# A change to a kernel

A Trainium2 kernel in Tile. Each change is traced through the code before it is run; then its result is given, and at the end why.

## The inputs

From the reference program:

~~~python
D_MODEL = 1024
BATCH = 1
SEQ = 256
DEPTH = 1
M_HEADS = 4
M_HEAD_DIM = D_MODEL // (2 * M_HEADS)
M_CHUNK = 64
CONV_W = 4
A_HEADS = 8
A_KV_GROUPS = 2
A_HPG = A_HEADS // A_KV_GROUPS
A_HEAD_DIM = D_MODEL // (2 * A_HEADS)
CMP_BLOCK = 32
CMP_STRIDE = 16
SEL_BLOCK = 64
SEL_TOP_N = 16
WINDOW = 512
Q_BLOCK = 128
FORCED_BONUS = 1e3
NUM_BUCKETS = 32
MAX_DISTANCE = 128
N_EXPERTS = 32
TOP_K = 4
D_EXPERT = D_MODEL
SWIGLU_LIMIT = 7.0
SWIGLU_ALPHA = 1.702
EXPERT_ROWS = 128
EPS = 1e-6
D_MIX = M_HEADS * M_HEAD_DIM + A_HEADS * A_HEAD_DIM
SPLIT_SIZES = (
    M_HEADS * M_HEAD_DIM,
    M_HEADS * M_HEAD_DIM,
    M_HEADS * M_HEAD_DIM,
    M_HEADS * M_HEAD_DIM,
    M_HEADS,
    M_HEADS,
    A_HEADS * A_HEAD_DIM,
    A_KV_GROUPS * A_HEAD_DIM,
    A_KV_GROUPS * A_HEAD_DIM,
    A_KV_GROUPS * A_HEAD_DIM,
    A_KV_GROUPS * A_HEAD_DIM,
    A_KV_GROUPS * A_HEAD_DIM,
    A_KV_GROUPS * A_HEAD_DIM,
    A_HEADS * 3,
)
D_IN = sum(SPLIT_SIZES)
IDX_DIM = 64
def setup_inputs(seed=0):
    out = dict(first_inputs(seed))
    for name, value in second_inputs(seed + 1).items():
        if name != "x":
            out[name + "_2"] = value
    return out
def setup_inputs(seed=0):
    import zlib
    import numpy as np
    out = dict(_drawn_inputs(seed))
    spreads = {}
    factors = {'g_post_ffn': 4.075,
     'pos_cmp_k': 200.0,
     'b_router': 4.311,
     'b_up': 8.0,
     'b_down': 8.0,
     'ada_b_2': 8.0,
     'q_norm_g_2': 8.0,
     'k_norm_g_2': 8.0,
     'idx_k_ln_g_2': 83.279,
     'idx_k_ln_b_2': 200.0,
     'conv_b_2': 8.0,
     'd_skip_2': 5.772,
     'ssm_norm_g_2': 3.676,
     'a_log_2': 29.384}
    for name, (base, spread) in spreads.items():
        noise = np.random.default_rng([zlib.crc32(name.encode()), seed]).standard_normal(out[name].shape)
        drawn = base * np.exp(spread * noise) if base else spread * noise
        out[name] = jnp.asarray(drawn.astype(out[name].dtype))
    for name, factor in factors.items():
        out[name] = (out[name] * factor).astype(out[name].dtype)
    return out
~~~

## The kernel

This version passes the check below. Parts that the changes do not touch are left out, as marked.

~~~python
import numpy as np
from collections import deque
from contextlib import ExitStack
import concourse.bass as bass
import concourse.tile as tile
from concourse import mybir
F32 = mybir.dt.float32
F32R = mybir.dt.float32r
BF = mybir.dt.bfloat16
I32 = mybir.dt.int32
U32 = mybir.dt.uint32
AF = mybir.ActivationFunctionType
OP = mybir.AluOpType
AX = mybir.AxisListType
PSUM = bass.MemoryType.PSUM
# ... lines 16 to 18 left out
S, D = 256, 1024
# ... lines 20 to 126 left out
NE = 32
class Stream:
    def __init__(self, nc, loads):
        self.nc, self.loads = nc, loads
        self.free, self.tiles, self.next, self.until = deque(), {}, 0, {}
    def add(self, pool, tags, until=None):
# ... lines 133 to 135 left out
    def pump(self):
        while self.free and self.next < len(self.loads):
# ... lines 138 to 140 left out
            a, b, src = self.loads[self.next]
# ... lines 142 to 151 left out
class Flow:
# ... lines 153 to 156 left out
        self.pe, self.engines, self.bias = pe, engines, 0.0
# ... lines 158 to 187 left out
    def halves(self, parts, after=None):
# ... lines 189 to 227 left out
        while any(p is not None for p in self.pend):
# ... lines 229 to 231 left out
    def early(self, blocks, n, bias=0.0, between=None):
# ... lines 233 to 243 left out
        self.bias, b = bias, self.bias
        for w in got:
            w[1]()
        self.bias = b
# ... lines 248 to 250 left out
    def group(self, name, n, products, then, blocks, before=None):
# ... lines 252 to 256 left out
        for j, (parts, after) in enumerate(blocks):
# ... lines 258 to 261 left out
        def run():
            give = lambda: self.done.add(("g", name))
# ... lines 264 to 271 left out
def build(tc, A, out):
    nc = tc.nc
    ACT, SP = nc.scalar, nc.sync
    PE = Load(nc.tensor, PE_PRICES)
    V, G = (Load(e, p, lambda: PE.t) for e, p in ((nc.vector, DVE_PRICES), (nc.gpsimd, POOL_PRICES)))
    top = ExitStack()
    top.enter_context(tc.manual_schedule())
    con = top.enter_context(tc.tile_pool(name="con", bufs=1))
# ... lines 280 to 286 left out
    loads, at = [], {}
    def plan(name, ls):
        at[name] = range(len(loads), len(loads) + len(ls))
# ... lines 290 to 306 left out
        at[n] = []
# ... lines 308 to 424 left out
        V.tensor_scalar(sc, th, 0.5, None, op0=OP.mult)
# ... lines 426 to 441 left out
    def mod_out(t2, out, bias, nq):
        out, bias = (x.rearrange("p (q i) -> p i q", i=4) for x in (out, bias))
# ... lines 444 to 446 left out
    def row_of(out, col, tiles, back=None):
# ... lines 448 to 460 left out
    def norm_rows(xn, x, ss, pool, third=0):
# ... lines 462 to 566 left out
        V.tensor_tensor(ang, ang, nr, op=OP.add)
        V.tensor_scalar(cosin[:, :, 1], ang, PI, -PI, op0=OP.min, op1=OP.max)
        ACT.activation(cosin, cosin, AF.Sin)
    def block2(ss=None):
        bk = ExitStack()
        sb = bk.enter_context(tc.tile_pool(name="b2", bufs=1))
# ... lines 573 to 579 left out
        V.t = G.t = PE.t = 0.0
# ... lines 581 to 584 left out
        if ss is None:
            ss = T("ss4", [128, 2])
# ... lines 587 to 616 left out
        def idx_lane():
# ... lines 618 to 633 left out
            sq = T("kisq", [128, 2, 64])
# ... lines 635 to 711 left out
        def head_norm(t, h0, n, g):
            s2 = T("hn", [128, 2, n], bufs=2, tag=f"hn{n}")
            jk = [T("hjk", [128, 512], bufs=2) for _ in range(2)]
# ... lines 715 to 759 left out
        def att_heads():
            P, M, X = {}, {}, {}
# ... lines 762 to 824 left out
        def cb_lane():
            for q in range(4):
                p = PB("pcb")
                PE.matmul(p[:, 0:256], bcT[:, q, 0:128], bcT[:, 4 + q], start=True, stop=True)
                PE.matmul(p[:, 256:384], bcT[:, q, 128:256], bcT[:, 4 + q, 128:256], start=True, stop=True,
                          skip_group_check=True)
# ... lines 831 to 841 left out
        def xc_lane(g):
            for i in range(2):
# ... lines 844 to 847 left out
                V.tensor_tensor(xc[:, i, 512 * g:512 * g + 512].rearrange("p (h d) -> p h d", h=8),
                                p.rearrange("p (h d) -> p h d", h=8),
                                dt[:, i, 8 * g:8 * g + 8, None].to_broadcast([128, 8, 64]), op=OP.mult)
        def ssm_v(c):
            v = T("sv", [128, 2, 2, 2, 128], F32R, bufs=2)
            for i in range(2):
                G.tensor_tensor(v[:, i], ui[:, None, None, :].to_broadcast([128, 2, 2, 128]),
                                ahl[:, i, :, 2 * c:2 * c + 2, None].to_broadcast([128, 2, 2, 128]), op=OP.mult)
            return v
        def ssm_lane():
# ... lines 858 to 860 left out
            for c in range(16 + 2):
                if c < 16:
# ... lines 863 to 866 left out
                    for j in range(2):
                        PE.matmul(t1[:, 256:512], slr, ahl[:, 0, j, 2 * c:2 * c + 2, None].to_broadcast([128, 2, 128]),
                                  start=j == 0, stop=False, skip_group_check=True)
                        PE.matmul(t1[:, 256:512], onr, vc[:, 1, j].rearrange("p h l -> p (h l)"), start=False, stop=j == 1,
                                  skip_group_check=True)
# ... lines 872 to 879 left out
                if 0 < c < 17:
                    e = E.pop(c - 1)
                    t = Y[c - 1] = PB("pys")
                    for k in range(2):
                        h = 2 * (c - 1) + k
                        o = t[64 * k:64 * k + 64]
                        PE.matmul(o[:, 0:256], xc[:, 0, 64 * h:64 * h + 64], e[:, 0:2, k], start=True, stop=False,
                                  skip_group_check=True)
                        PE.matmul(o[:, 128:256], xc[:, 1, 64 * h:64 * h + 64], e[:, 2, k], start=False, stop=True,
                                  skip_group_check=True)
                yield
                if c < 16:
                    e = E[c]
                    V.tensor_tensor(e, e, cbm[:, c // 4, :, None, :].to_broadcast([128, 3, 2, 128]), op=OP.mult)
# ... lines 894 to 904 left out
        def za_lane(g):
            def f(t, free):
# ... lines 907 to 909 left out
                for c in range(2):
                    ACT.activation(th[c], t[c], AF.Tanh, scale=0.5)
# ... lines 912 to 919 left out
        def ga_lane(g):
            def f(t, free):
# ... lines 922 to 927 left out
                for c in range(2):
                    ACT.activation(v[c], t[c], AF.Tanh, scale=0.5)
# ... lines 930 to 947 left out
        def zs_lane(g):
            def f(t, free):
# ... lines 950 to 954 left out
                for c in range(2):
                    ACT.activation(th[c], t[c], AF.Tanh, scale=0.5)
# ... lines 957 to 962 left out
        def zs_mul(g, th):
# ... lines 964 to 968 left out
            for c in range(2):
                ACT.activation(th[c], v[c], AF.Square)
# ... lines 971 to 973 left out
            for a in range(2):
                for i in range(2):
                    PE.matmul(tq[:, i:i + 1], th[0][:, 256 * a + 128 * i:256 * a + 128 * i + 128], ones[:, 0:1],
                              start=a == 0 and i == 0, stop=a == 1, skip_group_check=True)
# ... lines 978 to 981 left out
            rsqrt(r, q, sb, G)
            yield 2
            lane("c", zs_norm(g, r))
        def zs_norm(g, r):
            tb = PA("prb")
            for i in range(2):
                PE.transpose(tb[:, 128 * i:128 * i + 128], r[:, i:i + 1].to_broadcast([128, 128]), ident)
# ... lines 989 to 996 left out
        def branch(name, src, n, ready, after=None):
            i0, m = at[name][0], len(at[name])
            t, yks = [], []
            def mm(k, m_, w):
# ... lines 1001 to 1005 left out
                for c in range(4):
                    cc = 4 * m_ + c
                    for n_, (wi, hi) in enumerate(PASS):
                        PE.matmul(t[cc // 2][:, 256 * (cc % 2):256 * (cc % 2) + 256], w[wi][:, 128 * c:128 * c + 128],
                                  yk[hi], start=k == 0 and n_ == 0 and cc % 2 == 0, stop=k == n - 1 and n_ == 2,
                                  skip_group_check=True)
                if after and k == n - 1 and m_ == 1:
                    after(t)
            for k in range(n):
                raw = ws.get(i0 + k // 2)
                ready(k)
                yk = cols(src[:, k], sb)
# ... lines 1018 to 1028 left out
        gg = T("gg3", [128, D], tag="cbm")
# ... lines 1030 to 1036 left out
        def merge(k):
# ... lines 1038 to 1040 left out
            ACT.copy(yk[0][:, k], u)
        def mm(k, m_, w):
            if k == 0:
                to.append([(PB if m_ else PA)("pout") for i in range(2)])
            for i in range(2):
                for n_, (wi, hi) in enumerate(PASS):
                    PE.matmul(to[m_][i], yk[hi][:, k, 128 * i:128 * i + 128], w[wi], start=k == 0 and n_ == 0,
                              stop=k == 7 and n_ == 2)
            if k == 7:
                sl = slice(512 * m_, 512 * m_ + 512)
                for i in range(2):
                    y = T("hjk", [128, 512], bufs=2)
                    V.tensor_tensor(y, to[m_][i], gg[:, sl], op=OP.mult)
                    (V if m_ and i else G).tensor_tensor(xt[:, i, sl], xt[:, i, sl], y, op=OP.add)
                    SP.dma_start(ov_[:, i, sl], xt[:, i, sl])
# ... lines 1056 to 1068 left out
    ar = big.enter_context(tc.tile_pool(name="ar", bufs=1))
    AR = lambda j, name, shape, dt=F32: ar.tile(shape, dt, name=name, tag=f"s{j}")
    LAST = at["idx"][0]
    give = lambda *js: ws.add(ar, [f"s{j}" for j in js], LAST)
# ... lines 1073 to 1076 left out
    sb = b1.enter_context(tc.tile_pool(name="b1", bufs=1))
# ... lines 1078 to 1085 left out
    TL = lambda name, shape, dt=F32, bufs=1, tag=None: sb.tile(shape, dt, name=name, tag=tag or name, bufs=bufs)
    T = lambda name, shape, dt=F32, bufs=1, tag=None: se.tile(shape, dt, name=name, tag=tag or name, bufs=bufs)
    ws.add(wA, WA)
    give(10)
# ... lines 1090 to 1097 left out
    silu_c(sb)
    wc = AR(5, "wc", [128, 2, 16, 64])
    kz = AR(7, "pcT", [128, 8, 256])
    pcT = kz
    G.memset(pcT, 0.0)
    xn = AR(2, "xn", [128, 2, D])
    ss = T("ss", [128, 2])
    for i in range(2):
        ACT.activation(xn[:, i], xt[:, i], AF.Square, accum_out=ss[:, i:i + 1])
    norm_rows(xn, xt, ss, sb)
# ... lines 1108 to 1111 left out
    def bu_lane():
        bu, bh = AR(8, "bu", [128, 1024]), AR(9, "bh", [128, 3, 512], BF)
# ... lines 1114 to 1117 left out
        for j in range(3):
# ... lines 1119 to 1123 left out
            if j < 2:
                ACT.copy(bu[:, 512:1024], bh[:, j])
# ... lines 1126 to 1130 left out
        V.tensor_reduce(sel, ident.rearrange("p (g e) -> p e g", g=4), axis=AX.X, op=OP.add)
    t = PY("pmod")
    xT = AR(9, "xTn", [128, 8, 256])
# ... lines 1134 to 1138 left out
    ACT.copy(w8[:, :256], tb[:8, :256])
    d8 = dr.tile([8, 384], F32, name="d8")
    ACT.dma_start(d8, w8)
    for j in range(8):
        mod_part(t, f"ada0{j}", j, 0, 4, j == 0, j == 7)
        if 1 < j < 6:
            for k in (2 * j - 4, 2 * j - 3):
                ev(xT[:, k], xk(k))
    t2 = PB("pmodT")
    m = mod_rows(t, sb)
# ... lines 1149 to 1152 left out
    hs = [AR(3 + j, f"h{j}", [128, 8, 256], F32R) for j in range(2)]
    first = fl.early(blocks("qa", 4), 3)
    hk = h_halves(hs, lambda k: xT[:, k], a1, modc[:, 0:8], lambda: T("hf", [128, 256], bufs=2))
    bias = AR(0, "bias", [128, 8, 256])
    trev = AR(6, "trev", [128, 8, 256])
    def bias_lane():
# ... lines 1159 to 1170 left out
        for j in range(4):
# ... lines 1172 to 1174 left out
            ev(bias[:, 2 * j:2 * j + 2].rearrange("p a b -> p (a b)"), tf)
        done.add("bias")
    kz = AR(1, "kz", [128, 2, 2, 2, 256])
# ... lines 1178 to 1193 left out
    def qa_lane(t, free):
        qo["qa"] = AR(2, "qo", [128, 2, 1024])
        qaT = qo["q"] = qo["qa"][:, 0].rearrange("p (c t) -> p c t", c=4)
        for c in range(2):
            ACT.activation(qaT[:, 2 * c:2 * c + 2].rearrange("p a b -> p (a b)"), t[c], AF.Copy, scale=0.125)
        yield
    def kv_blocks():
        for j, (p, after) in enumerate(blocks("kva", 2)):
# ... lines 1202 to 1209 left out
    def kv_lane(t, free):
        for br in range(2):
            src = t[1][:, 256 * br:256 * br + 256]
            for g in range(2):
                for o in range(2):
                    (ACT.copy if o else V.tensor_copy)(kz[64 * o:64 * o + 64, br, o, g], src[64 * g:64 * g + 64])
            yield
        for i in range(2):
            ev(vtok[:, :, i], t[2 + i][:, :256].rearrange("p (b d) -> p b d", b=2))
            ACT.activation(gate[:, i], t[2 + i][:, 256:280], AF.Tanh, scale=0.5)
        lane("a", att_lane())
        yield
        V.tensor_scalar(gate, gate, 0.5, 0.5, op0=OP.mult, op1=OP.add)
        for i, n in enumerate(("pos_k", "pos_v")):
            for g in range(2):
                for b in range(2):
                    base = t[0][64 * g:64 * g + 64, 256 * i + b:256 * i + b + 1]
                    v = bass.AP(tensor=base.tensor, offset=base.offset, ap=[list(base.ap[0]), [2, 16], [16, 15]])
                    V.tensor_tensor(xcmp[i][64 * b:64 * b + 64, :, g], v,
                                    par(n)[64 * b:64 * b + 64, :, None].to_broadcast([64, 16, 15]), op=OP.add)
# ... lines 1230 to 1232 left out
    def cmp_lane():
# ... lines 1234 to 1238 left out
        for l in range(16):
            PE.matmul(t[:30, 64:128], xcmp[1][:, l].rearrange("p g i -> p (g i)"), wc[:, 1, l], start=l == 0, stop=l == 15,
                      skip_group_check=True)
# ... lines 1242 to 1247 left out
        N = (7, 15)
        tt = [t[:, 128 * i:128 * i + 120].rearrange("p (h s) -> p h s", h=8) for i in range(2)]
        for i in range(2):
            for c in range(4):
                PE.matmul(tt[i][:, 2 * c:2 * c + 2, :N[i]], qo["q"][:, c, 128 * i:128 * i + 128],
                          kcz[:, :, 15 * (c // 2):15 * (c // 2) + N[i]], start=i == 0 and c == 0, stop=True,
                          skip_group_check=True)
# ... lines 1255 to 1257 left out
        R = range(2)
        wide = lambda i, j: mx[:, i, j, :, None].to_broadcast([128, 8, N[i]])
        for i in R:
            V.tensor_tensor(s[i], tt[i][:, :, :N[i]], bias[:, :, 31 + 128 * (1 - i)::16][:, :, :N[i]], op=OP.add)
        for i in R:
            V.tensor_reduce(mx[:, i, 0], s[i], axis=AX.X, op=OP.max)
        V.tensor_scalar(mx[:, :, 0], mx[:, :, 0], -1.0e20, None, op0=OP.max)
        for i in R:
            V.tensor_tensor(s[i], s[i], wide(i, 0), op=OP.subtract)
        yield
        for i in R:
            ACT.activation(s[i], s[i], AF.Exp)
        yield
        for i in R:
            V.tensor_reduce(mx[:, i, 1], s[i], axis=AX.X, op=OP.add)
# ... lines 1273 to 1275 left out
        for i in R:
            for g in range(2):
                V.tensor_tensor(sc_[i][:, 4 * g:4 * g + 4, 15 * g:15 * g + N[i]], s[i][:, 4 * g:4 * g + 4],
                                wide(i, 2)[:, 4 * g:4 * g + 4], op=OP.mult)
        yield
        for i in R:
# ... lines 1282 to 1289 left out
    def att_lane():
        units = [(h, br) for h in range(8) for br in range(2)]
        n = len(units)
        P, M, S, W, X = {}, {}, {}, {}, {}
        ty = None
        qaT = qo["q"]
        for k in range(n + 3):
            u = k - 3
            if 0 <= u:
# ... lines 1299 to 1303 left out
                pT = X.pop(u)
                PE.matmul(o[:, 0:256], vtok[:, br, 0, 64 * g:64 * g + 64], pT[:, 0:256], start=br == 0, stop=False,
                          skip_group_check=True)
                PE.matmul(o[:, 128:256], vtok[:, br, 1, 64 * g:64 * g + 64], pT[:, 256:384], start=False, stop=False,
                          skip_group_check=True)
# ... lines 1309 to 1313 left out
            if k < n:
                h, br = units[k]
                t = S[k] = PA("psc")
                PE.matmul(t[:, 0:128], qaT[:, h // 2, 0:128], kz[:, br, h % 2, h // 4, 0:128], start=True, stop=True)
                PE.matmul(t[:, 128:384], qaT[:, h // 2, 128:256], kz[:, br, h % 2, h // 4, :], start=True, stop=True,
                          skip_group_check=True)
            if 0 <= k - 1 < n:
                m = M[k - 1]
                for i, (a, b) in enumerate(((0, 128), (128, 384))):
                    ACT.activation(P[k - 1][:, a:b], P[k - 1][:, a:b], AF.Exp, bias=m[:, i:i + 1], accum_out=m[:, 2 + i:3 + i])
            if 0 <= u and units[u][0] % 2 and units[u][1]:
# ... lines 1325 to 1327 left out
                for hh in (h - 1, h):
                    PE.matmul(ty[64 * (hh % 2):64 * (hh % 2) + 64, 0:256], vcm, pcT[:, hh], start=False, stop=True,
                              skip_group_check=True)
            yield
            if k < n:
                h, br = units[k]
                t = S.pop(k)
                m = M[k] = T("mx", [128, 6], bufs=3)
                p = P[k] = T("P", [128, 384], bufs=3)
                V.tensor_tensor_reduce(p[:, 0:128], t[:, 0:128], bias[:, h, 128:256], op0=OP.add, op1=OP.max, scale=1.0,
                                       scalar=-3.0e38, accum_out=m[:, 0:1])
                V.tensor_tensor_reduce(p[:, 128:384], t[:, 128:384], bias[:, h], op0=OP.add, op1=OP.max, scale=1.0,
                                       scalar=-3.0e38, accum_out=m[:, 1:2])
                V.tensor_scalar(m[:, 0:2], m[:, 0:2], -1.0, None, op0=OP.mult)
            if 0 <= k - 1 < n:
# ... lines 1343 to 1345 left out
                for i, (a, b) in enumerate(((0, 128), (128, 384))):
# ... lines 1347 to 1349 left out
            if 0 <= k - 2 < n:
                x = X[k - 2] = T("pT", [128, 384], bufs=2)
                ACT.copy(x, W.pop(k - 2)[:, :384])
# ... lines 1353 to 1357 left out
    def put_y(c, v):
        if yc[0] is None:
            yc[:] = [AR(8 + j, f"yc{j}", [128, 8, 256], F32R) for j in range(2)]
        n = v.shape[-1]
        o = 0
        ACT.copy(yc[0][:, c, o:o + n], v)
        V.tensor_tensor(yc[1][:, c, o:o + n], v, yc[0][:, c, o:o + n], op=OP.subtract)
        done.add(("y", c))
    qk = AR(6, "qk", [128, 8, 256])
# ... lines 1367 to 1373 left out
    def o_lane(t, free):
        qo["o"] = og = qo["qa"][:, 1].rearrange("p (i d) -> p i d", i=2)
        for i in range(2):
            ACT.activation(og[:, i], t[i], AF.Tanh, scale=0.5)
        yield
        G.tensor_scalar(og, og, 0.5, 0.5, op0=OP.mult, op1=OP.add)
# ... lines 1380 to 1383 left out
    def if_products(t, w, j):
        for k in range(8):
            for n, (wi, hi) in enumerate(PASS):
                PE.matmul(t[0][:64, :256], w[wi][:, 64 * k:64 * k + 64], hs[hi][:, k], start=k == 0 and n == 0,
                          stop=k == 7 and n == 2)
    def if_lane(t, free):
        while "pcT" not in done:
            yield
        gr = AR(5, "gr", [4, 8, 256])
        bif = par("b_if")
        ig, fx, u, z, z2, s_, cum, am = (gr[:, i] for i in range(8))
        grs["R"] = ig
# ... lines 1396 to 1400 left out
        ACT.activation(u, u, AF.Exp, scale=-1.0)
        yield
        V.tensor_scalar(z, u, 2.0, None, op0=OP.add)
        V.reciprocal(z, z)
        G.tensor_tensor(z, z, u, op=OP.mult)
        yield from log1p_from(s_, z, z2, G)
        G.tensor_scalar(fx, fx, 0.0, None, op0=OP.min)
        yield
        G.tensor_scalar(s_, s_, -2.0, None, op0=OP.mult)
        G.tensor_tensor(fx, s_, fx, op=OP.add)
# ... lines 1411 to 1415 left out
        V.tensor_tensor(am, ig, cum, op=OP.subtract)
        V.tensor_tensor_scan(ig, am, z, -3.0e38, OP.max, OP.add)
        V.tensor_tensor(cum, cum, ig, op=OP.add)
        yield
        t = PB("pam")
        for j, src in enumerate((am, cum)):
            for i in range(2):
                PE.transpose(t[:, (2 * j + i) * 4:(2 * j + i) * 4 + 4], src[:, 128 * i:128 * i + 128], ident[:4, :4])
        yield
        V.tensor_copy(acol.rearrange("p a b -> p (a b)"), t[:, 0:8])
        ACT.activation(emc.rearrange("p a b -> p (a b)"), t[:, 8:16], AF.Exp, scale=-1.0)
    fin = {}
    def mlstm_lane():
# ... lines 1429 to 1431 left out
        ig = grs["R"]
        for hp in range(2):
            tb = PB("pRb")
            for j in range(2):
                h = 2 * hp + j
                PE.matmul(tb[:, 256 * j:256 * j + 256], ident[0:4, h:h + 1].to_broadcast([4, 128]), ig, start=j == 0, stop=True,
                          skip_group_check=True)
            yield
            if hp:
                give(5)
# ... lines 1442 to 1449 left out
            ACT.activation(w, w, AF.Exp, scale=-1.0)
            for j in range(2):
# ... lines 1452 to 1454 left out
                PE.matmul(tq[:, 256:384], qk[:, 4 + h, 128:256], qk[:, h, 128:256], start=True, stop=True, skip_group_check=True)
# ... lines 1456 to 1463 left out
                PE.matmul(nm[:, 1], w[:, j, 128:256], vext[:, 0, h], start=True, stop=False, skip_group_check=True)
                PE.matmul(nm[:, 1], w[:, j, 256:384], vext[:, 1, h], start=False, stop=True, skip_group_check=True)
# ... lines 1466 to 1478 left out
        for h in range(4):
            sl = slice(128 * h, 128 * h + 128)
            (G if h % 2 else V).tensor_tensor(ym[:, :, sl], ym[:, :, sl], og[:, :, sl], op=OP.mult)
# ... lines 1482 to 1488 left out
        fin["t"] = AR(6, "fin", [128, 1536])
        yield from row_of(fin["t"][:, 0:1024], ggc, at_once(PB))
    ggc = TL("ggc", [128, 8])
    a2 = con.tile([128, 8], F32, name="a2")
    b2 = modc[:, 24:32]
# ... lines 1494 to 1497 left out
    def ada_lane(owner, js, t):
        k = MODS[js[0]][:-1]
        if js[0] in (0, 8, 12, 16):
            mrow[k] = mod_rows(t, sb)
# ... lines 1502 to 1509 left out
        out, bias, lo = {"ada1": (modc[:, 16:32], "b_ada", 16), "ada2": (modc[:, 32:40], "b_ada", 32),
                         "ada3": (modc[:, 40:48], "b_ada", 40), "mod1": (mod2c[:, 16:24], "ada_b2", 16)}[k]
        w = out.shape[1]
        mod_out(t2, out, par(bias)[:, lo:lo + w], w // 4)
        done.add(("g", k))
        if k == "ada1":
            V.tensor_tensor(ggc, modc[:, 16:24], par("g_post_mix"), op=OP.mult)
        if k == "ada2":
            V.scalar_tensor_tensor(a2, modc[:, 32:40], 1.0, par("g_pre_ffn"), op0=OP.add, op1=OP.mult)
            V.tensor_tensor(wra, wr, a2[:, :, None].to_broadcast([128, 8, 32]), op=OP.mult)
# ... lines 1520 to 1533 left out
    def along(n, before=None):
        steps = ada(n)
        def f(j):
            if j - 1 in AFTER[n]:
                next(steps)
            if before:
                before(j)
        return f, steps
    lane("a", bias_lane())
    def group(n, kind, q, f, before=None):
        b, steps = along(n, before)
        fl.group(n, 2, kind, (q, f), first if n == "qa" else blocks(n, 4), b)
        for _ in steps:
# ... lines 1547 to 1552 left out
    until(lambda: "bias" in done)
# ... lines 1554 to 1559 left out
    fl.plain(lambda: give(3, 4))
    t = []
    def wo(k, m_, first, last, w):
# ... lines 1563 to 1565 left out
        for i in range(2):
            for n, (wi, hi) in enumerate(PASS):
# ... lines 1568 to 1583 left out
    R = range(2)
    sq, ss, rs = TL("sq1", [128, 4]), TL("ss1", [128, 2]), TL("rs1", [128, 2])
    gg1 = fin["t"][:, 0:1024]
    xq = AR(2, "xq", [128, 2, D])
    for i in R:
        for m in R:
            ACT.activation(fin["t"][:, 1024:1536], t[2 * i + m], AF.Square, accum_out=sq[:, 2 * i + m:2 * i + m + 1])
            V.tensor_tensor(xq[:, i, 512 * m:512 * m + 512], t[2 * i + m], gg1[:, 512 * m:512 * m + 512], op=OP.mult)
    tl = PB("pbrow")
    acc(tl[:, 0:32], [(b2[:, k:k + 1].to_broadcast([128, 128]), wr[:, k]) for k in range(8)])
    V.tensor_reduce(ss, sq.rearrange("p (i m) -> p i m", m=2), axis=AX.X, op=OP.add)
    rstd(rs, ss)
# ... lines 1596 to 1601 left out
    for i in R:
        V.scalar_tensor_tensor(xt[:, i], xq[:, i], rs[:, i:i + 1], xt[:, i], op0=OP.mult, op1=OP.add)
        ACT.activation(xq[:, i], xt[:, i], AF.Square, accum_out=s2[:, i:i + 1])
    x2T = AR(1, "x2T", [128, 8, 256])
    for i in R:
        for k0 in (0, 4):
            tp = PA("px2T")
            for k in range(4):
                PE.transpose(tp[:, 128 * k:128 * k + 128], xt[:, i, 128 * (k0 + k):128 * (k0 + k) + 128], ident)
            (ACT.copy if k0 else V.tensor_copy)(x2T[:, k0:k0 + 4, 128 * i:128 * i + 128],
# ... lines 1612 to 1616 left out
    for k in range(8):
        o = 32 * (k % 4)
        PE.matmul(tl[o:o + 32, 0:256], wra[:, k], x2T[:, k], start=k < 4, stop=k >= 4, skip_group_check=True)
    late = AR(7, "late", [128, 1760])
    lp = late[:, 0:256]
    ACT.copy(lp, tl[:, 0:256])
    tl = PA("plog2")
    for i in R:
        PE.matmul(tl[:, 32 * i:32 * i + 32], lp[:, 128 * i:128 * i + 128], sel, start=i == 0, stop=True, skip_group_check=True)
    mod0(M0[0], M0[1])
    pos = con.tile([128, 2, 32], F32, name="pos")
# ... lines 1628 to 1635 left out
    for i in R:
        V.scalar_tensor_tensor(lg[:, i], tl[:, 32 * i:32 * i + 32], r2[:, i:i + 1], brow, op0=OP.mult, op1=OP.add)
    for i in R:
        V.max(mx[:, i], lg[:, i])
    for i in R:
        V.max_index(ix[:, i], mx[:, i], lg[:, i])
    V.tensor_copy(ixf, ix)
    wide = [128, 2, 4, 32]
    V.tensor_tensor(hit, cs("iota32")[:, None, None, :].to_broadcast(wide), ixf[:, :, 0:4, None].to_broadcast(wide), op=OP.is_equal)
    with nc.allow_low_precision(reason="ones and zeros"):
        V.tensor_reduce(member, hit.rearrange("p i j e -> p i e j"), axis=AX.X, op=OP.add)
    tp = PB("ppos")
    PE.matmul(tp[:, 0:32], us16, member[:, 0], start=True, stop=True)
    PE.matmul(tp[:, 32:64], ones16, member[:, 0], start=True, stop=False, skip_group_check=True)
    PE.matmul(tp[:, 32:64], us16, member[:, 1], start=False, stop=True, skip_group_check=True)
    tc_ = PA("pcnt")
    acc(tc_[:1, 0:32], [(ones16[:, 0:1], member[:, i]) for i in R])
    xn = xq
    xh = [AR(8 + i, f"xh{i}", [128, 2, D], F32R) for i in R]
    for i in R:
        ACT.activation(xh[0][:, i], xt[:, i], AF.Copy, scale=r2[:, i:i + 1])
        V.tensor_scalar(xn[:, i], xt[:, i], r2[:, i:i + 1], None, op0=OP.mult)
    V.scalar_tensor_tensor(pos, tp[:, 0:64].rearrange("p (i e) -> p i e", i=2), 1.0, member, op0=OP.add, op1=OP.mult)
    V.tensor_scalar(pos, pos, -1.0, None, op0=OP.add)
    V.tensor_copy(counts, tc_[:1, 0:32])
    V.tensor_reduce(cmf, tc_[:1, 0:32], axis=AX.X, op=OP.max)
    V.tensor_copy(cmax, cmf)
    for e, c in ((V, slice(0, 512)), (G, slice(512, 1024))):
        e.tensor_tensor(xh[1][:, :, c], xn[:, :, c], xh[0][:, :, c], op=OP.subtract)
    mod0(M0[1], 8)
    bd, gT = late[:32, 0:D], late[:32, D:D + 256]
    ACT.dma_start(bd, A["b_down"])
    mrow = mod_rows(tm, sb)
    t2 = PB("pmodT")
    mod_T(mrow, t2)
    mod_out(t2, mod2c[:, 0:16], par("ada_b2")[:, 0:16], 4)
    b1.close()
    mo = ExitStack()
    sb = mo.enter_context(tc.tile_pool(name="mo", bufs=1))
    pa = mo.enter_context(tc.tile_pool(name="pa", bufs=1, space=PSUM))
    ps = mo.enter_context(tc.tile_pool(name="pm", bufs=2, space=PSUM))
# ... lines 1677 to 1705 stand in the diff
        V.tensor_scalar(sm[:, :, 0:1], mx[:, :, 0:1], -1.0, None, op0=OP.mult)
        for i in range(2):
            ACT.activation(pr[:, i], mx[:, i, 0:4], AF.Exp, bias=sm[:, i, 0:1], accum_out=sm[:, i, 1:2])
        V.reciprocal(sm[:, :, 1:2], sm[:, :, 1:2])
        V.tensor_tensor(pr, pr, sm[:, :, 1:2].to_broadcast([128, 2, 4]), op=OP.mult)
        V.tensor_tensor(hit, hit, pr[:, :, :, None].to_broadcast(wide), op=OP.mult)
        V.tensor_reduce(gates, hit.rearrange("p i j e -> p i e j"), axis=AX.X, op=OP.add)
        V.tensor_scalar(ghalf, gates, 0.5, None, op0=OP.mult)
        yield
        tg = PM("pgT")
        for i in range(2):
            PE.transpose(tg[:32, 128 * i:128 * i + 128], gates[:, i], ident)
# ... lines 1718 to 1725 stand in the diff
        for q in range(4):
            PE.matmul(U[32 * q:32 * q + 32], e96[:, e:e + 1].to_broadcast([96, 32]),
                      bu3.rearrange("p (b c) -> p b c", b=2)[:, :, 256 * q:256 * q + 256], start=True, stop=False,
                      skip_group_check=True)
    def up_k(U, x, k, wt):
        for q in range(4):
            PE.matmul(U[32 * q:32 * q + 32], x, wt.rearrange("p a (b c) -> p (a b) c", b=2)[:, :, 256 * q:256 * q + 256],
                      start=False, stop=k == 7, skip_group_check=True)
    def swiglu(U, act, lc, th):
        V.tensor_scalar(act, U[:, 0:256], 7.0, None, op0=OP.min)
        V.tensor_scalar(lc, U[:, 256:512], -7.0, 7.0, op0=OP.max, op1=OP.min)
        ACT.activation(th, act, AF.Tanh, scale=0.5 * 1.702)
        V.scalar_tensor_tensor(act, th, 1.0, act, op0=OP.add, op1=OP.mult)
        V.scalar_tensor_tensor(act, lc, 1.0, act, op0=OP.add, op1=OP.mult)
    def act_T(act, dst):
        t = PM("paT")
        for c in range(2):
            PE.transpose(t[:, 128 * c:128 * c + 128], act.rearrange("p (f c) -> p c f", c=2)[:, c], ident)
        ACT.copy(dst, t[:, :256].rearrange("p (c s) -> p c s", c=2))
    def slots(e, s0, tag, bufs=1):
        gt = sb.tile([128, 2, 128], F32, name="gt", tag="gt" + tag)
        for i in range(2):
            V.tensor_scalar(gt[:, i].rearrange("p (r w) -> p r w", r=4), iota[:, None, s0:s0 + 32].to_broadcast([128, 4, 32]),
                            pos[:, i, e:e + 1], ghalf[:, i, e:e + 1], op0=OP.is_equal, op1=OP.mult)
        yield
        t = PM("pG")
        for i in range(2):
            PE.transpose(t[:, 128 * i:128 * i + 128], gt[:, i], ident)
        g = sb.tile([128, 256], F32, name=tag, tag=tag, bufs=bufs)
        V.tensor_copy(g, t[:, :256])
        yield g
    def down(aT, wd):
        t = PM("pY")
        for k in range(8):
            h, c = divmod(k, 2)
            for q in range(4):
# ... lines 1762 to 1787 stand in the diff
        for k in range(8):
            for j, (h, i) in enumerate(((0, 0), (1, 0), (0, 1), (1, 1))):
                PE.matmul(t[:, 32 * k:32 * k + 32], xh[h][:, i, 128 * k:128 * k + 128], So[:, i],
                          start=k == 0 and j == 0, stop=j == 3, skip_group_check=True)
        for k in range(8):
            src, c = t[:, 32 * k:32 * k + 32], slice(k, k + 1)
            if k % 2:
                ACT.activation(x[:, k], src, AF.Identity, bias=b2[:, c], scale=a2[:, c])
            else:
                V.tensor_scalar(x[:, k], src, a2[:, c], b2[:, c], op0=OP.mult, op1=OP.add)
        return x
    def chunk_up(e, x, wu, act, P=PO):
        U = P("pUo")
        up_bias(e, U)
        for k in range(8):
            up_k(U, x(k), k, wu(k))
        lc, th = (sb.tile([128, 256], F32, name=n, tag=n) for n in ("lco", "tho"))
        swiglu(U, act, lc, th)
    def chunk_down(e, b, act, wd):
        gl_ = slots(e, 32 * b, "Go")
        next(gl_)
        a = sb.tile([128, 2, 128], F32, name="aTo", tag="aTo")
        act_T(act, a)
        g = next(gl_)
        y_out(down(a, wd), yz[2])
        scatter(g, yz[2])
    hints = (ET.PE,)
    def announce(what, e):
        tc.mark_branch_hint_location(f"{what}{e}", hint=rv[e] > 32, engines=hints)
# ... lines 1817 to 1823 stand in the diff
            with tc.If(rv[e] > 64):
                chunk_down(e, 2, ov[:, 2 * (e % 2) + 1], wd)
            chunk_down(e, 1, ov[:, 2 * (e % 2)], wd)
    def far(e, r, b=3):
        with tc.If(r > 32 * b):
            x = gather_chunk(e, b)
            def weights(src, k):
                t = AR(3 + k % 2, "wf", [128, 2048])
                v = t.rearrange("p (a b) -> p a b", a=src[0])
# ... lines 1833 to 1856 stand in the diff
        if e < NE:
            i0 = at[f"up{e}"][0]
# ... lines 1859 to 1865 stand in the diff
            announce("up", e)
            act, lc, th = (sb.tile([128, 256], F32, name=n, tag=n, bufs=b) for n, b in (("act", 2), ("lc", 1), ("th", 1)))
            if e:
                gs = slots(e - 1, 0, "G", 2)
# ... lines 1870 to 1880 stand in the diff
                    rv[e + 1] = counted(e + 1)
            swiglu(U, act, lc, th)
            if e > 8:
                next(tb, None)
            over_up(e, wu, xT)
            if e == NE - 1:
                announce("down", e)
            for j in range(8):
                ws.done(i0 + j)
        if e:
            d0 = at[f"down{e - 1}"][0]
            wd = [ws.get(d0 + k) for k in range(4)]
            if e == NE:
                gs = slots(e - 1, 0, "G", 2)
                next(gs)
                g = next(gs)
                over_down(e - 1, wd)
                tc.mark_branch_hint_location("far", hint="LikelyTaken", engines=hints)
            else:
                announce("down", e - 1)
            y_out(down(aT[e - 1], wd), yz[e % 2])
        if e < NE:
            aT[e] = sb.tile([128, 2, 128], F32, name="aT", tag="aT", bufs=2)
            act_T(act, aT[e])
        if e:
            scatter(g, yz[e % 2])
            if e < NE:
# ... lines 1908 to 1929 stand in the diff
        ACT.activation(jk, xt[:, i], AF.Square, accum_out=s3[:, i:i + 1])
    mo.close()
    bx.close()
    big.close()
    block2(s3)
    top.close()
_OUT = ((1, 256, 1024), "float32")
def kernel(**inputs):
    import concourse.bacc as bacc
    from concourse.bass_utils import run_bass_kernel_spmd as run
    nc = bacc.Bacc("TRN2", target_bir_lowering=False, num_devices=1)
    arrays, aps = {}, {}
    for name, a in prep(inputs).items():
        arrays[f"in_{name}"] = a
        aps[name] = nc.dram_tensor(f"in_{name}", a.shape, mybir.dt.from_np(a.dtype), kind="ExternalInput").ap()
    out = nc.dram_tensor("out_0", _OUT[0][1:], mybir.dt.from_np(np.dtype(_OUT[1])), kind="ExternalOutput").ap()
# ... lines 1946 to 1949 left out
~~~

## The check

Each version is built for the chip and then run in the instruction-level simulator with its race detector on. The run must end, and the outputs must be finite and agree with the reference within bounds. A version can fail by a data race, a semaphore race, a deadlock, NaN or inf, wrong values, a read of memory that it has not written, or a refusal by the build. The simulator fills memory that was never written with NaN and refuses most reads of bytes that still belong to an earlier tile. Tile gives a tile its slot at its first write; tiles of one tag take their slots in the order in which the code first writes them, while other ready work may be reordered; a deadlock over slots is found when the kernel is built.

## Change 1, to the kernel above

~~~diff
--- before.py
+++ after.py
@@ -1677,29 +1677,28 @@
     PU = lambda name: ps.tile([128, 512], F32, name=name, tag="u", bufs=1)
     PM = lambda name: ps.tile([128, 512], F32, name=name, tag="m")
     PO = lambda name: ps.tile([128, 512], F32, name=name, tag="o", bufs=1)
-    yacc = [[pa.tile([128, 512], F32, name=f"yacc{i}{n}") for n in range(2)] for i in range(2)]
+    yacc = pa.tile([128, 4, 2, 256], F32, name="yacc")
     give(6, 2)
     iota = cs("iota")
     rv = {}
-    def gather(x, e0, n):
-        S_ = sb.tile([128, 2, n, 64], F32R, name="S", tag="S")
+    def gather(x, x3, e0):
+        S_ = sb.tile([128, 2, 384], F32R, name="S", tag="S")
         for i in range(2):
-            V.tensor_tensor(S_[:, i], iota[:, None, 0:64].to_broadcast([128, n, 64]),
-                            pos[:, i, e0:e0 + n, None].to_broadcast([128, n, 64]), op=OP.is_equal)
-        for k0 in range(0, 8, 2):
+            for s0, w, o in ((0, 64, 0), (64, 32, 256)):
+                V.tensor_tensor(S_[:, i, o:o + 4 * w].rearrange("p (e s) -> p e s", e=4),
+                                iota[:, None, s0:s0 + w].to_broadcast([128, 4, w]),
+                                pos[:, i, e0:e0 + 4, None].to_broadcast([128, 4, w]), op=OP.is_equal)
+        for k in range(8):
             t = PM("pga")
-            for k in range(2):
-                for j, (h, i) in enumerate(((0, 0), (1, 0), (0, 1), (1, 1))):
-                    PE.matmul(t[:, 256 * k:256 * k + 64 * n], xh[h][:, i, 128 * (k0 + k):128 * (k0 + k) + 128],
-                              S_[:, i].rearrange("p e s -> p (e s)"), start=k == 0 and j == 0, stop=j == 3,
-                              skip_group_check=True)
-            for k in range(2):
-                src = t[:, 256 * k:256 * k + 64 * n].rearrange("p (e s) -> p e s", e=n)
-                c = slice(k0 + k, k0 + k + 1)
-                if k:
-                    ACT.activation(x[:, :n, k0 + k], src, AF.Identity, bias=b2[:, c], scale=a2[:, c])
+            for j, (h, i) in enumerate(((0, 0), (1, 0), (0, 1), (1, 1))):
+                PE.matmul(t[:, 0:384], xh[h][:, i, 128 * k:128 * k + 128], S_[:, i], start=j == 0, stop=j == 3)
+            c = slice(k, k + 1)
+            for o, n, d in ((0, 64, x), (256, 32, x3)):
+                src = t[:, o:o + 4 * n].rearrange("p (e s) -> p e s", e=4)
+                if (n == 64) == (k % 2 == 0):
+                    V.tensor_scalar(d[:, :, k], src, a2[:, c], b2[:, c], op0=OP.mult, op1=OP.add)
                 else:
-                    V.tensor_scalar(x[:, :n, k0 + k], src, a2[:, c], b2[:, c], op0=OP.mult, op1=OP.add)
+                    ACT.activation(d[:, :, k], src, AF.Identity, bias=b2[:, c], scale=a2[:, c])
             yield
     def gates_lane():
         pr, sm = sb.tile([128, 2, 4], F32, name="pr"), sb.tile([128, 2, 2], F32, name="sm")
@@ -1718,8 +1717,8 @@
         ACT.copy(gT, tg[:32, :256])
         yield
         for i in range(2):
-            for n in range(2):
-                PE.matmul(yacc[i][n], gT[:, 128 * i:128 * i + 128], bd[:, 512 * n:512 * n + 512], start=True, stop=False,
+            for q in range(4):
+                PE.matmul(yacc[:, q, i], gT[:, 128 * i:128 * i + 128], bd[:, 256 * q:256 * q + 256], start=i == 0, stop=False,
                           skip_group_check=True)
         yield
     def up_bias(e, U):
@@ -1762,26 +1761,20 @@
                 PE.matmul(t[32 * q:32 * q + 32, 0:256], aT[:, c, 32 * h:32 * h + 32],
                           wd[k // 2][:, k % 2, 256 * q:256 * q + 256], start=k == 0, stop=k == 7, skip_group_check=True)
         return t
-    yz = [sb.tile([128, 512], F32, name=f"yz{j}") for j in range(3)]
-    for y in yz:
-        G.memset(y, 0.0)
+    yz = [sb.tile([128, 256], F32, name=f"yz{j}") for j in range(3)]
     def y_out(t, y):
-        for q in range(4):
-            o, c = 32 * q, 256 * (q % 2)
-            (ACT.copy if q % 2 else V.tensor_copy)(y[o:o + 32, c:c + 256], t[o:o + 32, 0:256])
+        ACT.copy(y[:, 0:128], t[:, 0:128])
+        V.tensor_copy(y[:, 128:256], t[:, 128:256])
     def scatter(g, y):
         for i in range(2):
-            for n in range(2):
-                o = slice(64 * n, 64 * n + 64)
-                PE.matmul(yacc[i][n], g[o, 128 * i:128 * i + 128], y[o], start=False, stop=False, skip_group_check=True)
-    ov = AR(1, "ov", [128, 8, 256])
-    xo = sb.tile([128, 8, 32], F32, name="xo")
-    def third(e):
-        with tc.If(rv[e] > 64):
-            gather_chunk(e, 2)
+            for q in range(4):
+                o = slice(32 * q, 32 * q + 32)
+                PE.matmul(yacc[:, q, i], g[o, 128 * i:128 * i + 128], y[o], start=False, stop=False, skip_group_check=True)
+    ovx = AR(1, "ov", [128, 8, 256])
+    ov, xT3 = ovx[:, 0:4], ovx[:, 4:8].rearrange("p e (k s) -> p e k s", k=8)
     def gather_chunk(e, b):
-        So = sb.tile([128, 2, 32], F32R, name="So", tag="So")
-        x = xo
+        So = sb.tile([128, 2, 384], F32R, name="So", tag="S")[:, :, 0:32]
+        x = xT3[:, 0]
         for i in range(2):
             V.tensor_scalar(So[:, i], iota[:, 32 * b:32 * b + 32], pos[:, i, e:e + 1], None, op0=OP.is_equal)
         t = PM("pgo")
@@ -1817,7 +1810,7 @@
     def over_up(e, wu, xT):
         with tc.If(rv[e] > 32, label=f"up{e}"):
             with tc.If(rv[e] > 64):
-                chunk_up(e, lambda k: xo[:, k], wu, ov[:, 2 * (e % 2) + 1], PM)
+                chunk_up(e, lambda k: xT3[:, e % 4, k], wu, ov[:, 2 * (e % 2) + 1], PM)
             chunk_up(e, lambda k: xT[:, e % 4, k, 32:64], wu, ov[:, 2 * (e % 2)])
     def over_down(e, wd):
         with tc.If(rv[e] > 32, label=f"down{e}"):
@@ -1833,24 +1826,23 @@
                 SP.dma_start(v, src[2])
                 return v
             lu, ld = block_loads(A["w_up"][e], 0, 2048, 1), down_tiles(e)
-            chunk_up(e, lambda k: x[:, k], lambda k: weights(lu[k], k), ov[:, 4])
+            chunk_up(e, lambda k: x[:, k], lambda k: weights(lu[k], k), ov[:, 0])
             wf = {}
             class Late:
                 def __getitem__(self, k):
                     if k not in wf:
                         wf[k] = weights(ld[k], k)
                     return wf[k]
-            chunk_down(e, b, ov[:, 4], Late())
+            chunk_down(e, b, ov[:, 0], Late())
             if b < 7:
                 far(e, r, b + 1)
     aT = {}
     gl, tb = gates_lane(), tables(sb)
     counted = lambda e: nc.values_load(counts[0:1, e:e + 1], engines=(ET.PE, ET.Activation, ET.DVE), min_val=0, max_val=256)
     rv[0] = counted(0)
-    third(0)
     for e in range(NE + 1):
         if e == NE - 1:
-            gg2, ggc = AR(7, "gg2", [128, D]), sb.tile([128, 8], F32, name="ggc2")
+            gg2, ggc = sb.tile([128, D], F32, name="gg2"), sb.tile([128, 8], F32, name="ggc2")
             V.tensor_tensor(ggc, modc[:, 40:48], par("g_post_ffn"), op=OP.mult)
             for _ in row_of(gg2, ggc, at_once(PM)):
                 pass
@@ -1859,7 +1851,7 @@
             steps = iter(())
             if e % 4 == 0:
                 xT = AR(0, "xT", [128, 4, 8, 64])
-                steps = gather(xT, e, min(4, NE - e))
+                steps = gather(xT, xT3, e)
                 next(steps)
             U = PU("pU")
             up_bias(e, U)
@@ -1870,11 +1862,12 @@
                 next(gs)
             wu = lambda k: ws.get(i0 + k)
             for k in range(8):
-                if k % 2 == 0:
-                    next(steps, None)
+                next(steps, None)
                 up_k(U, xT[:, e % 4, k, 0:32], k, wu(k))
                 if e == 0 and k < 3:
                     next(gl)
+                    if k == 2:
+                        give(7)
                 if e and k == 2:
                     g = next(gs)
                 if k == 3 and e < NE - 1:
@@ -1908,22 +1901,18 @@
                 over_down(e - 1, wd)
             for k in range(4):
                 ws.done(d0 + k)
-        if e < NE - 1:
-            third(e + 1)
     many = (ET.PE, ET.Activation, ET.DVE, ET.SP)
     with tc.If(nc.values_load(cmax[0:1, 0:1], engines=many, min_val=0, max_val=256) > 96, label="far"):
         for e in range(NE):
             far(e, nc.values_load(counts[0:1, e:e + 1], engines=many, min_val=0, max_val=256))
-    sq, ss, rs = (sb.tile([128, n], F32, name=f"{m}3") for m, n in (("sq", 4), ("ss", 2), ("rs", 2)))
+    ss, rs = (sb.tile([128, 2], F32, name=f"{m}3") for m in ("ss", "rs"))
     yg = AR(8, "yg", [128, 2, D])
     jk = AR(0, "jk", [128, D])
     s3 = con.tile([128, 2], F32, name="ss4")
-    for n in (1, 0):
-        for i in range(2):
-            sl = slice(512 * n, 512 * n + 512)
-            ACT.activation(jk[:, 0:512], yacc[i][n], AF.Square, accum_out=sq[:, 2 * i + n:2 * i + n + 1])
-            V.tensor_tensor(yg[:, i, sl], yacc[i][n], gg2[:, sl], op=OP.mult)
-    V.tensor_reduce(ss, sq.rearrange("p (i m) -> p i m", m=2), axis=AX.X, op=OP.add)
+    wide = lambda t: t.rearrange("p (q c) -> p q c", q=4)
+    for i in R:
+        ACT.activation(wide(jk), yacc[:, :, i], AF.Square, accum_out=ss[:, i:i + 1])
+        V.tensor_tensor(wide(yg[:, i]), yacc[:, :, i], wide(gg2), op=OP.mult)
     rstd(rs, ss)
     for i in R:
         V.scalar_tensor_tensor(xt[:, i], yg[:, i], rs[:, i:i + 1], xt[:, i], op0=OP.mult, op1=OP.add)
~~~

### Trace

1. The diff, hunk by hunk.
- `yacc`: four `[128, 512]` PSUM tiles become one `[128, 4, 2, 256]` fp32 tile in pool `pa`.
- `gather`: `S_` becomes `[128, 2, 384]`; one 384-column group per `k` in tag "m"; the evacuation writes `x` (64 wide) and `x3` (32 wide) on VectorE and ScalarE.
- `gates_lane`: the `bd` seed writes `yacc[:, q, i]` with `start=i == 0`.
- `yz` shrinks to `[128, 256]`, its memsets go, `y_out` becomes two full-partition copies, and `scatter` uses 32-partition slices.
- `ovx` in slot `s1` is split into `ov` and `xT3`; `xo` and `third` go; `So` moves to tag "S".
- `over_up` reads `xT3[:, e % 4, k]`; `far` uses `ov[:, 0]`.
- `gg2` moves from `s7` to `sb`; `give(7)` is added at `e == 0, k == 2`; `next(steps, None)` runs on every `k`.
- The tail reads `yacc[:, :, i]` and accumulates straight into `ss`.

2. Banks and flags of `yacc`. A partition holds 4·2·256·4 = 8192 bytes, four banks, as before. `yacc[:, q, i]` starts at byte 2048q + 1024i, so bank q holds both token halves. The PSUM total is 4 + 1 ("u") + 2 ("m") + 1 ("o") = 8 banks. Does `i == 1` without `start` add onto stale data? The loop runs `i = 0` for all q first, and each start clears the bits of bank q on all four quadrants, since the output has 128 partitions. At `i = 1` columns 256..511 have clear bits and are overwritten. No later start touches `yacc`, so the seed survives.

3. `gather` values. Columns 0..255 of `S_` hold four experts × slots 0..63, and columns 256..383 hold four experts × slots 64..95. `iota[:, 64:96]` is in range, as `far` already reads `iota` up to column 255. The output of 384 fp32 fits one bank. `x3[:, :, k]` is `[128, 4, 32]`, matching `src`. At even `k` VectorE takes the 64-wide part and ScalarE the 32-wide part; odd `k` swaps them. Both read one bank of one tile, which Tile serializes between two engines.

4. Pacing of `steps`. The first `next(steps)` emits chunk 0. The loop's call at `k = 0` emits chunk 1, at `k = 6` chunk 7, and at `k = 7` the generator ends. Each `up_k` at `k` reads chunk `k`, emitted one call earlier. All of `xT3` for the group is written before `over_up(e)`.

5. Lifetime of `xT3`. The gather at e = 4 rewrites it after `over_up(3)`, its last reader in the group; `over_down` reads only `ov[:, 0:4]`. The indices `2 * (e % 2) + 1` reach 3 at most. In `far`, `gather_chunk` writes `xT3[:, 0]` and `chunk_up` writes `ov[:, 0]`, which are disjoint parts of `ovx`, each written before it is read. `So` shares the single "S" slot, but every `S_` has finished its readers by the end of e = 28.

6. `yz` without the memsets. `down` writes `t[32q:32q+32, 0:256]` for q = 0..3, so all 128 partitions × 256 columns are written. The two copies in `y_out` cover columns 0..127 and 128..255. Every byte that `scatter` reads as `y[o]` was written by the preceding `y_out`, so no NaN enters. Quadrant q of `y` holds output columns 256q..256q+255 for the 32 slots, and `g[o]` holds the same 32 slots in each quadrant through the `r=4` broadcast in `slots`. The product lands in `yacc[:, q, i]`, the right columns.

7. Row tiles in `scatter`. The operands `g[o, ...]` and `y[o]` start at partition 32q, so each matmul is a K = 32 row tile at row 0, 32, 64 or 96. The Trainium skill, "TensorE: Matmul & The Clock Gate", lists these four positions as legal and says that such tiles run concurrently. Do two row tiles meet in one bank? Within one `scatter`, row tile q always writes bank q. The eight writes go to banks 0, 1, 2, 3, 0, 1, 2, 3, and each bank sees one row tile only. The Trainium skill, "PSUM — Partial Sum Buffer", states the collision for different row tiles writing one bank and quadrant, and measured it for tiles of one tiling mode; that case does not arise here.

8. Neighbours on TensorE. The seed has K = 32 on partitions 0..31 (`late[:32]`), row tile 0, and writes all four banks. The first `scatter` writes banks 1..3 from row tiles 1..3. Could they overlap? The seed is emitted at e = 0, k = 2, by the third `next(gl)`. The first `scatter` comes at e = 1 and reads `yz[1]`, which depends on `down`, `act_T` and `swiglu` of expert 0, whose `U` is finished by matmuls issued after the seed. Matmuls complete in program order, so the seed is done by then. A `scatter` for the overflow chunks keeps the same mapping of tile to bank. What remains open is how the dependency tracking treats several row tiles inside one four-bank tile; by bank the writes are disjoint.

9. `give(7)`. Slot `s7` holds `late`, with `bd` and `gT`, last read by the seed, which is emitted directly before the `give`. Tile releases `late` after all its accessors, so a streamed load waits for the seed. Whether `late` has other views, such as `brow`, `hit` or `gates`, stands in lines left out. Their printed reads in `gates_lane` all precede the third `next(gl)`. `ghalf` is read by `slots` to the end; its allocation is left out, and no printed line places it in `late`. The body of `Stream.add` is also left out. With `gg2` moved away, no printed line claims `s7` again.

10. SBUF growth in `mo`. `gg2` adds 4096 bytes, and `S_` grows from 2048 to 3072. `yz` falls by 3072, `xo` by 1024 and `So` by 256. The net is +768 bytes, less the small `sq3`; the total cannot be formed from the printed lines.

11. The tail. `yacc[:, :, i]` is `[128, 4, 256]` with a step of one bank inside the partition row of the tile, and trn2 engines may read several banks in one instruction. Column (q, c) is model column 256q + c, matching `wide(gg2)`. `accum_out` sums 1024 squares into `ss[:, i]`. ScalarE and VectorE read the same banks, and Tile orders such pairs. The local `wide` lambda replaces the list that `gates_lane` closes over, but only after that generator's use at e = 0.

12. Weighing. No printed line shows a certain fault. The riskiest new access is the 32-row `scatter` into the single `yacc` tile, closed by `yacc[:, q, i]` paired with `o = slice(32 * q, 32 * q + 32)`. Lesser risks are `give(7)` against unseen views of `late` and the 768 bytes of space. The forecast is a pass.

Verdict before the run: it passes the check (chance of passing: 66 in 100).

### Result

The version passed the check. It also gave the right result on a Trainium2 chip.

## Why change 1 passed

A near version failed with a data race:

~~~text
PsumBankConflict: PSUM bank conflict (core 0): PE WRITE(yacc10_2454) and the earlier PE WRITE(yacc10_2454) both use PSUM bank 2, partitions 0-31, and nothing orders them: the earlier instruction is PE instruction #1299 and engine PE is only synchronized with PE instructions through #1295. PSUM collision: two Tensor Engine matmuls from different row tiles (stationary operands at SBUF partitions 32 and 0, tiling mode 32x128) write the same PSUM bank quadrant (partitions 0-127 and 0-127) without ordering. The PE array runs different row tiles of one tiling mode concurrently; on trn2 this is NRT error 1004 (PSUM_COLLISION) at 4 or more fp32 columns per matmul and silently wrong sums at 1-2 colum [cut]
~~~

From that version to this one (the hunks that bear on the fault; 2 others are left out):

~~~diff
--- before.py
+++ after.py
@@ -1678,5 +1678,5 @@
     PM = lambda name: ps.tile([128, 512], F32, name=name, tag="m")
     PO = lambda name: ps.tile([128, 512], F32, name=name, tag="o", bufs=1)
-    yacc = [[pa.tile([128, 512], F32, name=f"yacc{i}{n}") for n in range(2)] for i in range(2)]
+    yacc = pa.tile([128, 4, 2, 256], F32, name="yacc")
     give(6, 2)
     iota = cs("iota")
@@ -1767,9 +1767,8 @@
         V.tensor_copy(y[:, 128:256], t[:, 128:256])
     def scatter(g, y):
-        for r in range(2):
+        for i in range(2):
             for q in range(4):
-                i, o = (q + r) % 2, slice(32 * q, 32 * q + 32)
-                PE.matmul(yacc[i][q // 2][:, 256 * (q % 2):256 * (q % 2) + 256], g[o, 128 * i:128 * i + 128], y[o],
-                          start=False, stop=False, skip_group_check=True)
+                o = slice(32 * q, 32 * q + 32)
+                PE.matmul(yacc[:, q, i], g[o, 128 * i:128 * i + 128], y[o], start=False, stop=False, skip_group_check=True)
     ovx = AR(1, "ov", [128, 8, 256])
     ov, xT3 = ovx[:, 0:4], ovx[:, 4:8].rearrange("p e (k s) -> p e k s", k=8)
~~~

The riskiest place is `scatter`. Its operands `g[o, ...]` and `y[o]`, with `o = slice(32 * q, 32 * q + 32)`, make four row tiles, at partitions 0, 32, 64 and 96. The deciding rule is in both the message and the Trainium skill, "PSUM — Partial Sum Buffer": different row tiles of one tiling mode run concurrently and must not write one bank quadrant unordered.

The layout `[128, 4, 2, 256]` keeps this rule. `yacc[:, q, i]` starts at byte 2048q + 1024i, so row tile q writes only the q-th bank of `yacc`, for both `i`.

The near version wrote `yacc[i][q // 2]` with `i = (q + r) % 2`. `yacc[1][0]` was written at r = 0, q = 1 from partition 32, and three matmuls later at r = 1, q = 0 from partition 0. This fits the message's `yacc10` and "partitions 32 and 0". The columns were disjoint, but the bank was the same. That version on a chip: not run; the message gives error 1004 at this width.

The kernel before the change paired `yacc[i][n]` with `slice(64 * n, 64 * n + 64)`, also one row tile per bank.

The trace in hindsight. Step 7 decided it, pairing row tile q with bank q; step 2 supplied the byte offsets. The +768 bytes of step 10 recount as 4096 + 1024 − 3072 − 1024 − 256.

Step 9 rested on left-out lines: the other views of `late`, the allocation of `ghalf` and the body of `Stream.add`. Step 10 could not form a total.

The result settles that the build has space, that `give(7)` harms no later read on these inputs, and step 8's doubt about several row tiles in one four-bank tile. No run shows whether the `rv[e] > 64` and `far` branches were taken.

To carry over. When a change cuts matmul operands into 32-partition slices that accumulate into shared PSUM, list the bank that each row tile writes. Check that no bank quadrant receives unordered writes from two row tiles of one tiling mode, even at disjoint columns.
